# A change to a kernel

A Trainium2 kernel in Tile. Each change is traced through the code before it is run; then its result is given, and at the end why.

## The inputs

From the reference program:

~~~python
D_MODEL = 1024
BATCH = 1
SEQ = 1024
DEPTH = 1
DEC_BATCH = 8
DEC_SEQ = 1
PAST_LEN = 8192
PAGE_SIZE = 128
N_META = 16
D_MIX = D_MODEL
HG_WIDTH = D_MIX // 2
HG_HEAD_DIM = 128
HG_HEADS = HG_WIDTH // HG_HEAD_DIM
HG_CHUNK = 64
SSM_WIDTH = D_MIX - HG_WIDTH
SSM_HEAD_DIM = 64
SSM_HEADS = SSM_WIDTH // SSM_HEAD_DIM
SSM_GROUPS = 2
SSM_STATE = 128
SSM_CHUNK = 128
CONV_WIDTH = 4
CONV_DIM = SSM_WIDTH + 2 * SSM_GROUPS * SSM_STATE
D_FF = 2816
D_IN_PROJ = 4 * HG_WIDTH + SSM_WIDTH + CONV_DIM + SSM_HEADS
SPLITS = (HG_WIDTH, 2 * HG_WIDTH, 3 * HG_WIDTH, 4 * HG_WIDTH,
          4 * HG_WIDTH + SSM_WIDTH, 4 * HG_WIDTH + SSM_WIDTH + CONV_DIM)
EPS = 1e-6
kernel_name = 'hymba_hgrn2_mamba2_macaron_step'
_drawn_inputs = setup_inputs
def setup_inputs(seed: int = 0) -> dict:
    key = jax.random.key(seed)
    ks = jax.random.split(key, 32)
    f32 = jnp.float32
    def nrm(k, shape, scale):
        return scale * jax.random.normal(k, shape, f32)
    L = DEPTH
    dt0 = jnp.exp(jax.random.uniform(ks[20], (L, SSM_HEADS), f32, math.log(1e-3), math.log(1e-1)))
    return {
        'x_prompt': nrm(ks[0], (BATCH, SEQ, D_MODEL), 1.0),
        'x_sample': nrm(ks[1], (DEC_BATCH, DEC_SEQ, D_MODEL), 1.0),
        'state_hgrn': nrm(ks[2], (L, DEC_BATCH, HG_HEADS, HG_HEAD_DIM, HG_HEAD_DIM), 0.3),
        'state_ssm': nrm(ks[3], (L, DEC_BATCH, SSM_HEADS, SSM_HEAD_DIM, SSM_STATE), 0.1),
        'state_conv': nrm(ks[4], (L, DEC_BATCH, CONV_WIDTH - 1, CONV_DIM), 1.0),
        'meta_tokens': nrm(ks[5], (N_META, D_MODEL), 1.0),
        'lb_logits': nrm(ks[6], (L + 1, HG_WIDTH), 0.5),
        'norm_ffn1': 1.0 + nrm(ks[7], (L, D_MODEL), 0.02),
        'w_ffn1_gate': nrm(ks[8], (L, D_MODEL, D_FF), D_MODEL ** -0.5),
        'w_ffn1_up': nrm(ks[9], (L, D_MODEL, D_FF), D_MODEL ** -0.5),
        'w_ffn1_down': nrm(ks[10], (L, D_FF, D_MODEL), D_FF ** -0.5),
        'norm_mix': 1.0 + nrm(ks[11], (L, D_MODEL), 0.02),
        'w_in': nrm(ks[12], (L, D_MODEL, D_IN_PROJ), D_MODEL ** -0.5),
        'hg_norm': 1.0 + nrm(ks[13], (L, HG_WIDTH), 0.02),
        'conv_w': nrm(ks[14], (L, CONV_WIDTH, CONV_DIM), CONV_WIDTH ** -0.5),
        'conv_b': nrm(ks[15], (L, CONV_DIM), 0.01),
        'dt_bias': dt0 + jnp.log(-jnp.expm1(-dt0)),
        'a_log': jnp.log(jax.random.uniform(ks[21], (L, SSM_HEADS), f32, 1.0, 16.0)),
        'd_skip': 1.0 + nrm(ks[16], (L, SSM_HEADS), 0.1),
        'ssm_norm': 1.0 + nrm(ks[17], (L, SSM_WIDTH), 0.02),
        'w_out': nrm(ks[18], (L, D_MIX, D_MODEL), D_MIX ** -0.5),
        'norm_ffn2': 1.0 + nrm(ks[19], (L, D_MODEL), 0.02),
        'w_ffn2_gate': nrm(ks[22], (L, D_MODEL, D_FF), D_MODEL ** -0.5),
        'w_ffn2_up': nrm(ks[23], (L, D_MODEL, D_FF), D_MODEL ** -0.5),
        'w_ffn2_down': nrm(ks[24], (L, D_FF, D_MODEL), D_FF ** -0.5),
        'norm_final': 1.0 + nrm(ks[25], (D_MODEL,), 0.02),
    }
def setup_inputs(seed=0):
    import zlib
    import numpy as np
    out = dict(_drawn_inputs(seed))
    spreads = {}
    factors = {'norm_ffn1': 4.262,
     'hg_norm': 8.0,
     'conv_b': 4.043,
     'ssm_norm': 5.452,
     'norm_ffn2': 8.0,
     'norm_final': 2.804}
    for name, (base, spread) in spreads.items():
        noise = np.random.default_rng([zlib.crc32(name.encode()), seed]).standard_normal(out[name].shape)
        drawn = base * np.exp(spread * noise) if base else spread * noise
        out[name] = __import__('jax').numpy.asarray(drawn.astype(out[name].dtype))
    for name, factor in factors.items():
        out[name] = (out[name] * factor).astype(out[name].dtype)
    return out
~~~

## The kernel

This version passes the check below. Parts that the changes do not touch are left out, as marked.

~~~python
import math
from contextlib import ExitStack
import concourse.bass as bass
import concourse.tile as tile
from concourse import mybir
from concourse.masks import make_identity
from concourse._compat import with_exitstack
F32 = mybir.dt.float32
F32R = mybir.dt.float32r
U8 = mybir.dt.uint8
AF = mybir.ActivationFunctionType
ALU = mybir.AluOpType
# ... lines 13 to 15 left out
D = 1024
KT = D // P
# ... lines 18 to 21 left out
T = TP + NS
DFF = 2816
EPS = 1e-6
Q = T // 4
# ... lines 26 to 35 left out
    def __init__(self, K, tag="s"):
        self.K = K
        self.tag = tag
        self.left = 0
    def tile(self, shape, dt=F32):
        n = 1
        for s in shape[1:]:
            n *= s
        if n > self.left:
            self.cur = self.K.slot(self.tag)
            self.left = SW
        t = self.cur[: shape[0], SW - self.left : SW - self.left + n]
        self.left -= n
        if len(shape) == 3:
            t = t.rearrange("p (a b) -> p a b", a=shape[1])
        elif len(shape) == 4:
            t = t.rearrange("p (a b c) -> p a b c", a=shape[1], b=shape[2])
        return t
class Core:
# ... lines 55 to 60 left out
        self.tmp = ent(tc.tile_pool(name="tmp", bufs=2))
# ... lines 62 to 75 left out
    def slot(self, tag, w=SW, dt=F32):
        t = self.big.tile([P, SW], dt, tag=tag, name=self.uid(tag), bufs=SLOTS[tag])
        return t[:, :w]
    def t(self, w=CW):
        t = self.tmp.tile([P, 2 * Q], F32, tag="t", name=self.uid("t"), bufs=9)
        return t[:, :w]
# ... lines 82 to 87 left out
    def psum(self):
        assert not self.pairs
        return self.acc.tile([P, 512], F32, tag="acc", name=self.uid("acc"))
    def psm(self):
        return self.mis.tile([P, 512], F32, tag="mis", name=self.uid("mis"))
    def pack(self, tag="s"):
        return Pack(self, tag)
    def ws(self, dt=F32R):
        return self.wsp.tile([P, 1024], dt, tag="ws", name=self.uid("ws"))
    def weights(self, ap):
        n, c = 512 // ap.shape[-1], ap.shape[-1]
        out = []
        for part in [ap[:, b] for b in range(ap.shape[1])] if len(ap.shape) == 4 else [ap[:, k : k + n] for k in range(0, ap.shape[1], n)]:
            raw = self.raw()
            self.nc.sync.dma_start(raw.rearrange("p (k c) -> p k c", k=n), part)
            out.append(self.split_w(raw))
        return [[t[:, 512 * i + k * c : 512 * i + k * c + c] for t in out for k in range(n)] for i in range(2)]
    def split_w(self, raw, t=None):
        t = self.ws() if t is None else t
        w = raw.shape[1]
        self.split(raw, t[:, :w], t[:, 512 : 512 + w])
        return t
    def split(self, src, hi, lo):
        self.nc.scalar.copy(hi, src)
        self.nc.vector.tensor_sub(lo, src, hi.bitcast(F32))
    def mm3(self, ps, whi, wlo, xhi, xlo, first, last, more=False):
        mm = self.nc.tensor.matmul
        mm(ps, whi, xhi, start=first, stop=False, skip_group_check=more)
        mm(ps, whi, xlo, start=False, stop=False, skip_group_check=more)
        mm(ps, wlo, xhi, start=False, stop=last, skip_group_check=more)
    def rstd(self, out, ps, w, after=None):
        nc = self.nc
        if after is not None:
            with self.tc.issue_after(after.ins):
                ld = nc.scalar.preload_act_table_set("natural_log_exp_and_others")
            with self.tc.issue_after(ld.ins):
                return self.rstd(out, ps, w)
        r = self.t(w)
# ... lines 126 to 134 stand in the diff
        ld = nc.scalar.preload_act_table_set("natural_log_exp_and_others")
    with K.tc.issue_after(ld.ins):
        parts = [(v[:, s : s + T // 2], r[:, s : s + T // 2]) for s in (0, T // 2)]
        for vp, rp in parts:
            nc.scalar.activation(rp, vp, AF.Ln)
        for vp, rp in parts:
            nc.scalar.activation(rp, rp, AF.Exp, scale=-0.5, bias=K.lna)
        nc.vector.tensor_mul(v, v, r)
        nc.vector.scalar_tensor_tensor(v, v, -1.0, r, ALU.mult, ALU.mult)
        nc.vector.scalar_tensor_tensor(r, v, 3.0 * 2.0 ** (-2.0 / 3.0), r, ALU.add, ALU.mult)
class Norm:
    def __init__(self, K, h, spread=None):
# ... lines 147 to 152 stand in the diff
        return self.rt[q // 2][:, (q % 2) * Q : (q % 2) * Q + Q]
    def add(self, k, q):
        K = self.K
        hs = self.h[k][:, q * Q : q * Q + Q]
        if q not in self.sq:
            self.sq[q] = K.t(Q)
            self.an = K.nc.scalar.activation(self.sq[q], hs, AF.Square)
        else:
# ... lines 161 to 173 stand in the diff
        self.t = None
    def tile(self):
        if self.t is None:
            self.t = self.K.slot("u", T)
        return self.t
    def quarter(self, q):
        return self.tile()[:, q * Q : q * Q + Q]
    def lanes(self, n, cs):
        return self.tile().rearrange("p (c n t) -> p n c t", c=2, n=2)[:, n, cs]
def new_x(K):
    K.xhi, K.xlo = ([K.slot("u", T, F32R) for k in range(KT)] for i in range(2))
def plain_x(K, norm, wcol, q):
    cs = slice(q * Q, q * Q + Q)
    xn = {}
    def job(k):
        if k < KT:
            xn[k] = K.t(Q)
            K.nc.vector.scalar_tensor_tensor(xn[k], norm.h[k][:, cs], wcol[:, k : k + 1], norm.r(q), ALU.mult, ALU.mult)
            K.nc.scalar.copy(K.xhi[k][:, cs], xn[k])
        if k > 0:
            K.nc.vector.tensor_sub(K.xlo[k - 1][:, cs], xn[k - 1], K.xhi[k - 1][:, cs].bitcast(F32))
    return [lambda k=k: job(k) for k in range(KT + 1)]
ORDER = (1, 6, 2, 5, 7, 3, 4)
class Blocks:
    def __init__(self, K, half):
        self.K, self.half = K, half
        self.b, self.op = {}, {}
    def new(self, p):
        self.b[p] = self.K.slot("u", T)
        return self.b[p]
    def scaled(self, h, wcol, ps):
        for p in ps:
            k0, n = {1: (0, 0), 7: (0, 1), 2: (4, 0), 3: (4, 1)}[p]
            q = 2 * self.half + n
            t = self.new(p)
            for k in range(4):
                self.K.nc.scalar.activation(t[:, k * Q : k * Q + Q], h[k0 + k][:, q * Q : q * Q + Q], AF.Identity, scale=wcol[:, k0 + k : k0 + k + 1])
    def sum_(self, p):
# ... lines 212 to 215 left out
    def cast(self, p):
        hi = self.K.slot("u", T, F32R)
        self.op[p] = hi, None
        self.K.nc.scalar.copy(hi, self.b[p])
    def low(self, p):
        hi = self.op[p][0]
        lo = self.K.slot("u", T, F32R)
        self.op[p] = hi, lo
        self.K.nc.vector.tensor_sub(lo, self.b[p], hi.bitcast(F32))
def proj(K, wh, wl, evac, chunks=(0, 1, 2)):
    for c in chunks:
        c0, w = CHUNKS[c]
        ps = K.psum()[:, :w]
# ... lines 229 to 235 left out
class Steps:
    def __init__(self):
        self.steps = []
        self.at = {}
    def before(self, i, fn):
        self.at.setdefault(max(i, 0), []).append(fn)
    def add(self, mm, post=None):
# ... lines 243 to 253 left out
class Left:
    def __init__(self, K, srcs, n):
        self.K, self.n = K, n
# ... lines 257 to 261 left out
    def sum_(self, p):
        x, y, op = {5: (7, 4, ALU.add), 6: (5, 1, ALU.subtract), 7: (1, 7, ALU.subtract), 3: (2, 6, ALU.subtract)}[p]
# ... lines 264 to 266 left out
    def hi(self, p):
        self.w[p] = self.K.ws()
        self.K.nc.scalar.copy(self.w[p][:, : self.n * P], self.raw[p])
    def lo(self, p):
        w, t = self.n * P, self.w[p]
        self.K.nc.vector.tensor_sub(t[:, 512 : 512 + w], self.raw[p], t[:, :w].bitcast(F32))
    def split(self, p):
        self.hi(p)
        self.lo(p)
    def plan(self, S, s0, late, sums):
        for ps, ds, fn in (
            ((1, 7, 4, 2), (-11, -11, -10, -10), self.load),
            ((5, 6, 7, 3), [d + sums for d in (-7, -7, -6, -5)], self.sum_),
            (ORDER, [2 * i - 4 + late for i in range(7)], self.hi),
            (ORDER, [2 * i - 3 + late for i in range(7)], self.lo),
# ... lines 282 to 284 left out
def product(K, ps, w, op, n, first, last, more=False):
    for k in range(n):
        ks = slice(k * Q, k * Q + Q)
        wh, wl = (w[:, o + k * P : o + k * P + P] for o in (0, 512))
        K.mm3(ps, wh, wl, op[0][:, ks], op[1][:, ks], first and k == 0, last and k == n - 1, more)
class Unit:
    def __init__(self, K, w, ops, n, post):
        self.K, self.w, self.ops, self.n, self.post = K, w, ops, n, post
        self.ps = {}
    def bank(self, p, cs, mis):
        b = {2: 1, 3: 5, 4: 7}.get(p, p)
        if (b, cs) not in self.ps:
            K = self.K
            if len(cs) == 2:
                self.ps[b, cs] = K.psum2()[:, :, :Q]
            else:
                self.ps[b, cs] = (K.psm() if mis and b == 7 else K.psum())[:, None, :Q]
        return self.ps[b, cs]
    def step(self, S, p, c, cs, mis=False):
# ... lines 304 to 307 left out
        S.add(mm, (lambda: self.post(p, slice(cs[0], cs[-1] + 1), self.bank(p, cs, mis))) if c == cs[-1] else None)
# ... lines 309 to 314 left out
def pair(K, S, wg, wu, f, ops, spread, hid, late_r, first=None):
# ... lines 316 to 321 left out
    def temp(n, cs):
        if n not in tm:
            tm[n] = halves(K.t(2 * Q))
        return tm[n][:, cs]
    def times_r(n, i, cs, src=None):
        t = temp(n, cs)
        nc.vector.tensor_mul(t, t if src is None else src, spread.lanes(i, cs))
# ... lines 329 to 361 left out
    def product_(n, cs):
# ... lines 363 to 365 left out
        nc.vector.tensor_mul(halves(hid[0][:, n * 2 * Q : n * 2 * Q + 2 * Q])[:, cs], temp(f"g{n}", cs), temp(f"u{n}", cs))
    if not first:
        left.plan(S, s0, int(f == 1), 3 * int(f == 1))
        Unit(K, left.w, [o.op for o in ops], 4, post).both(S)
        return
    late = {}
    def post_first(p, cs, b):
        if p == 5:
            late[p] = b
        else:
            post(p, cs, b)
            if p == 6:
                post(5, cs, late[5])
# ... lines 379 to 390 left out
class Hidden:
    def __init__(self, K):
        self.K = K
        self.d = {p: K.dram.tile([P, 2, FP, Q], F32, name=K.uid("hd")) for p in ORDER}
    def jobs(self, S, i, hid, e0, e1):
        K = self.K
        t, b = {}, {}
        def block(n):
            return hid[n // 2][0][:, n % 2 * 2 * Q : n % 2 * 2 * Q + 2 * Q]
        def val(p):
            return b[p] if p in b else block({1: 0, 12: 1, 2: 2, 3: 3}[p])
        def sub(p, x, y):
# ... lines 403 to 405 left out
            o = (p in (6, 4)) * 2 * Q
            b[p] = t[s][:, o : o + 2 * Q]
# ... lines 408 to 411 left out
        for at, args in zip((e0 + 1, *(e1 + k for k in ks)), ((5, 12, 1), (6, 3, 5), (7, 3, 12), (4, 2, 6))):
            S.before(at, lambda args=args: sub(*args))
            S.before(at + 2, lambda p=args[0]: store(p))
        for at, p in ((e0 + 2, 1), (e1 + 1, 3), (e1 + 2, 2)):
            S.before(at, lambda p=p: store(p))
    def load(self, S, p, at):
        K = self.K
        op = [{}, {}]
        def load(g, c):
            i, n = GROUPS[g]
            op[c][g] = K.slot("u", n * Q, F32R), K.slot("u", n * Q, F32R)
            K.nc.sync.dma_start(op[c][g][1].bitcast(F32), self.d[p][:, c, i : i + n].rearrange("p n t -> p (n t)"))
        def hi(g, c):
            hi, lo = op[c][g]
            K.nc.scalar.copy(hi, lo.bitcast(F32))
        def lo(g, c):
            hi, lo = op[c][g]
            K.nc.vector.tensor_sub(lo, lo.bitcast(F32), hi.bitcast(F32))
        for (g, c), l, s in zip([(g, c) for g in range(3) for c in range(2)], *at):
            S.before(l, lambda g=g, c=c: load(g, c))
            S.before(s, lambda g=g, c=c: hi(g, c))
            S.before(s + 1, lambda g=g, c=c: lo(g, c))
        return op
def down(K, S, wdv, hidden, src, h, after):
    nc = K.nc
    s0 = len(S.steps)
    hs = []
    sums, w = {}, {}
    def tiles(j):
        for _ in range(2):
            h.append(K.slot("s", T))
            hs.append(h[-1].rearrange("p (c n t) -> p c n t", c=2, n=2))
    def residual(o, at):
        box = []
        def load():
            box.append(K.slot("u", T))
            nc.sync.dma_start(box[0], src(o))
        S.before(at - 8, load)
# ... lines 450 to 456 stand in the diff
            i, o = {11: (0, 0), 12: (1, 0), 21: (0, 1), 22: (1, 1)}[a]
            raw[a] = K.raw(n * P)
            nc.sync.dma_start(raw[a].rearrange("p (k c) -> p k c", k=n), wdv[:, 2 * i0 + i : 2 * (i0 + n) : 2, (2 * j + o) * P : (2 * j + o) * P + P])
        def val(x):
            return raw[x] if x in raw else sums[j, g]
        def sum_(x, y, op):
            if p == 5:
                if (j % 2, g) == (0, 0):
                    sums["slots"] = [K.slot("u", 1024) for _ in range(3)]
                sums[j, g] = sums["slots"][g][:, j % 2 * 512 : j % 2 * 512 + n * P]
            nc.vector.tensor_tensor(raw[22] if p == 7 else sums[j, g], val(x), val(y), op)
        def hi():
            src = val({1: 11, 7: 22, 4: 22, 2: 12}.get(p, 0))
            w[p, j, g] = K.ws() if tag is None else K.slot(tag, 1024, F32R)
            nc.scalar.copy(w[p, j, g][:, : n * P], src)
            box.append(src)
        def lo():
            t = w[p, j, g]
            nc.vector.tensor_sub(t[:, 512 : 512 + n * P], box[0], t[:, : n * P].bitcast(F32))
        box = []
        for a in {1: (11,), 5: (21, 22), 6: (11,), 7: (22,), 3: (12,), 4: (22,), 2: (12,)}[p]:
            S.before(b - 13, lambda a=a: load(a))
# ... lines 479 to 486 stand in the diff
        if p == 1:
            tiles(j)
            for i in range(2):
                for n in range(2):
                    nc.scalar.mul(hs[2 * j + i][:, cs, n], b, 0.5)
            return
        for i, n in {5: ((0, 1), (1, 1)), 6: ((0, 1), (1, 0), (1, 1)), 7: ((1, 0), (1, 1)), 3: ((0, 1),), 4: ((1, 0),), 2: ((0, 0),)}[p]:
            t = hs[2 * j + i][:, cs, n]
            nc.vector.scalar_tensor_tensor(t, b, 0.5, t, ALU.mult, ALU.add)
        for i, n in {3: ((0, 1), (1, 1)), 4: ((1, 0),), 2: ((0, 0),)}.get(p, ()):
            if then:
                for c in range(cs.start, cs.stop):
                    then(2 * j + i, 2 * c + n)
    for a, p in enumerate(DORDER):
        b = s0 + 24 * a
        if a == 0:
            at = [b + k for k in (-14, -11, -11, -9, -9, -7)], [b + k for k in (-8, -7, -6, -5, -4, -2)]
        else:
            at = [b - 22 + 3 * m for m in range(6)], [b - 16 + 3 * m for m in range(6)]
        op = hidden.load(S, p, at)
        if a < 6:
            for j in range(KT // 2):
                box = []
                for g in range(3):
                    pieces(p, j, g, b + 6 * j + 2 * g, None)
                    for c in range(2):
                        def mm(p=p, j=j, g=g, c=c, op=op, box=box):
                            if not box:
                                box.append(K.psum2()[:, :, :Q])
                            matmuls(p, j, g, c, op, box[0][:, c])
                        S.add(mm, (lambda p=p, j=j, box=box: post(p, j, slice(0, 2), box[0])) if (g, c) == (2, 1) else None)
        else:
            S.before(b, lambda: K.banks(1))
# ... lines 520 to 526 stand in the diff
                    for g in range(3):
                        def mm(p=p, j=j, g=g, c=c, op=op, box=box):
                            if not box:
                                box.append(K.psum()[:, :Q])
                            matmuls(p, j, g, c, op, box[0])
                        S.add(mm, (lambda p=p, j=j, c=c, box=box: post(p, j, slice(c, c + 1), box[0][:, None])) if g == 2 else None)
def ffn(K, wg, wu, wd, ops, spread, src, first, after, late_r):
    NF = DFF // P
    wgv = wg.rearrange("(k p) c -> p k c", p=P)
    wuv = wu.rearrange("(k p) c -> p k c", p=P)
    wdv = wd.rearrange("(f p) c -> p f c", p=P)
    E = mybir.EngineType
    with K.tc.manual_schedule(engines={E.PE, E.DVE, E.Activation, E.SP}):
        S = Steps()
        S.before(14, lambda: K.banks(2))
        hidden = Hidden(K)
        for i in range(NF // 2):
            hid, e = [], []
            for f in (2 * i, 2 * i + 1):
                hid.append([])
                pair(K, S, wgv, wuv, f, ops, spread, hid[-1], late_r, first if f == 0 else None)
                e.append(len(S.steps))
            hidden.jobs(S, i, hid, *([late_r + 6, max(late_r + 7, e[1])] if i == 0 else e))
        h = []
        down(K, S, wdv, hidden, src, h, after)
        S.run()
    return h
def constants(K, a):
    nc = K.nc
    cst = K.const
    K.ident = cst.tile([P, P], F32, name="ident")
    make_identity(nc, K.ident)
    K.ones = {}
    for n in (1, D):
        K.ones[n] = cst.tile([P, P], F32, name=f"ones{n}")
        nc.vector.memset(K.ones[n], 1.0 / n)
    K.eps = cst.tile([P, 1], F32, name="eps")
    nc.vector.memset(K.eps, EPS)
    K.lna = cst.tile([P, 1], F32, name="lna")
    nc.vector.memset(K.lna, -math.log(2.0) / 3.0)
def parameters(K, a):
# ... lines 568 to 578 left out
    K.col = K.const.tile([P, n - 8], F32, name="col")
    K.pc = {name: K.col[:, o - 8 : o - 8 + r] for name, (o, r) in off.items()}
    K.pc["norm_ffn1"] = first
    def columns(dst, src):
        m = src.shape[0]
        ps = K.psm()
# ... lines 585 to 587 left out
def constants_mix(K, a):
    nc = K.nc
    cst = K.const
    K.st = K.pack()
    K.tri = cst.tile([P, P], F32, name="tri")
    nc.gpsimd.affine_select(K.tri, K.ones[1], pattern=[[1, P]], compare_op=ALU.is_ge, fill=0.0, base=0, channel_multiplier=-1)
    K.mid = cst.tile([P, 32], U8, name="mid")
    for r in range(0, P, 32):
        nc.gpsimd.tensor_copy(K.mid[r : r + 32], K.ident[r : r + 32, r : r + 32])
    K.mask = {}
    for m in LEVELS[:5]:
# ... lines 599 to 601 left out
        on = K.ones[1][:, :64].rearrange("p (b i) -> p b i", i=m)
        nc.gpsimd.affine_select(fv, on, pattern=[[-2 * m, nb], [0, m]], compare_op=ALU.is_ge, fill=0.0, base=0, channel_multiplier=1)
# ... lines 604 to 607 left out
        K.mask[m] = u
# ... lines 609 to 613 left out
    nc.scalar.activation(e[:, 0:8], e[:, 0:8], AF.Exp)
    nc.vector.tensor_add(e[:, 8:12], e[:, 0:4], e[:, 4:8])
    nc.vector.reciprocal(e[:, 8:12], e[:, 8:12])
    K.lb = cst.tile([P, 4], F32, name="lb")
    K.oml = cst.tile([P, 4], F32, name="oml")
    nc.vector.tensor_mul(K.lb, e[:, 0:4], e[:, 8:12])
    nc.vector.tensor_scalar(K.oml, K.lb, -1.0, 1.0, ALU.mult, ALU.add)
    K.dtb = K.st.tile([P, 8])
    nc.sync.dma_start(K.dtb, a["dt_bias"].to_broadcast([P, 8]))
    K.an = K.st.tile([P, 8])
    nc.sync.dma_start(K.an, a["a_log"].to_broadcast([P, 8]))
    nc.scalar.activation(K.an, K.an, AF.Exp)
    nc.vector.tensor_scalar_mul(K.an, K.an, -1.0)
    K.dcol = K.st.tile([P, 4])
    for hf in range(2):
        nc.sync.dma_start(K.dcol[64 * hf : 64 * hf + 64, :], a["d_skip"].rearrange("l (j f) -> f l j", f=2)[hf].to_broadcast([64, 4]))
    K.sel16 = cst.tile([16, 8], F32, name="sel16")
    s2 = K.sml.tile([16, 8], F32, tag="s2", name="s2", bufs=1)
    nc.gpsimd.affine_select(K.sel16, K.ones[1][:16, :8], pattern=[[-1, 8]], compare_op=ALU.is_equal, fill=0.0, base=0, channel_multiplier=1)
    nc.gpsimd.affine_select(s2, K.ones[1][:16, :8], pattern=[[-1, 8]], compare_op=ALU.is_equal, fill=0.0, base=-8, channel_multiplier=1)
# ... lines 634 to 641 left out
class Input:
    def __init__(self, K, a, wcol, ops, spread):
        self.K, self.wcol, self.ops, self.spread = K, wcol, ops, spread
# ... lines 645 to 647 left out
        self.tiles = [(2 * Q * c + t0, min(P, 2 * Q - t0)) for c in range(2) for t0 in range(0, 2 * Q, P)]
        self.st = K.sml.tile([P, 3, 10], F32, tag="st0", name="st0", bufs=1)
        K.nc.vector.memset(self.st, 1.0)
        self.d = K.dram.tile([D, T], F32, name="xT")
    def load(self, *tiles):
        a = self.a
        parts = [(0, NM, a["meta_tokens"]), (NM, TP, a["x_prompt"][0]), (TP, T, a["x_sample"].rearrange("b s d -> (b s) d"))]
        for i in tiles:
            t0, n = self.tiles[i]
            self.x[i] = self.K.slot("s" if n == P else "u", w=D)[:n]
# ... lines 658 to 661 left out
    def place(self, i):
        K = self.K
        t0, n = self.tiles[i]
        m = 4 if n == P else 8
        ps = {}
        for b in range(0, KT, m):
            ps[b] = K.psm()
            for k in range(m):
                K.nc.tensor.transpose(ps[b][:, k * n : k * n + n], self.x[i][:, (b + k) * P : (b + k + 1) * P], K.ident[:n, :n])
        def parts(b):
            src = ps[4 * b // m * m].rearrange("p (k t) -> p k t", t=n) if n == P else ps[0][:, : KT * n].rearrange("p (k t) -> p k t", t=n)[:, 4 * b : 4 * b + 4]
            for q in range(4):
                c0, c1 = max(t0, q * Q), min(t0 + n, q * Q + Q)
                if c0 < c1:
                    yield q, slice(c0 - q * Q, c1 - q * Q), src[:, :, c0 - t0 : c1 - t0]
        def scaled(b):
            for q, cs, src in parts(b):
                w = self.wcol[:, 4 * b : 4 * b + 4, None].broadcast_to([P, 4, cs.stop - cs.start])
                K.nc.vector.tensor_tensor(self.block(b, q)[:, :, cs], src, w, ALU.mult)
# ... lines 681 to 683 left out
        return scaled, raw
    def place_k(self, k):
        K = self.K
        ps = K.psm()
        for i in range(4):
            K.nc.tensor.transpose(ps[:, i * P : i * P + P], self.x[5 + i][:, k * P : k * P + P], K.ident)
        for q, c0, c1 in ((2, 0, Q), (3, Q, 4 * P)):
            K.nc.scalar.activation(self.block(k // 4, q)[:, k % 4, : c1 - c0], ps[:, c0:c1], AF.Identity, scale=self.wcol[:, k : k + 1])
# ... lines 692 to 704 left out
        self.K.nc.scalar.activation(self.x[i], self.x[i], AF.Square, accum_out=self.st[:n, 0, i : i + 1])
    def store(self, half, bs=(0, 1)):
        dv = self.d.rearrange("(b k p) t -> b p k t", p=P, b=2)
        for q in (2 * half, 2 * half + 1):
            for b in bs:
                self.K.nc.sync.dma_start(dv[b][:, :, q * Q : q * Q + Q], self.raw[b, q])
    def rms(self):
        K = self.K
        token_rstd(K, *(self.st[:, j] for j in range(3)))
        self.diag = K.slot("u", T)
        for i, (t0, n) in enumerate(self.tiles):
            K.nc.scalar.activation(self.diag[:, t0 : t0 + n], K.ident[:, :n], AF.Identity, scale=self.st[:, 1, i : i + 1])
    def spread_r(self, q):
        K = self.K
        ps = K.psm()[:, :Q]
        K.nc.tensor.matmul(ps, K.ones[1], self.diag[:, q * Q : q * Q + Q], start=True, stop=True)
        K.nc.scalar.copy(self.spread.quarter(q), ps)
# ... lines 722 to 724 left out
def token_sqrt(K, v, r):
    K.nc.vector.tensor_scalar(v, v, 1.0 / D, EPS, ALU.mult, ALU.add)
    K.nc.scalar.activation(r, v, AF.Sqrt)
def token_newton(K, v, r, q):
# ... lines 729 to 732 left out
    nc.vector.tensor_scalar(q, q, -0.5, 1.5, ALU.mult, ALU.add)
    nc.vector.tensor_mul(r, r, q)
def ssm_project(K, a, o):
# ... lines 736 to 746 left out
        ps = K.psum()
# ... lines 748 to 751 left out
    sc = K.slot("u", w=D)[:24]
    nc.sync.dma_start(sc, a["state_conv"].rearrange("l b j c -> (l b j) c"))
    ps = K.psm()
# ... lines 755 to 758 left out
    K.xs = []
# ... lines 760 to 769 left out
    def conv(k, rt):
# ... lines 771 to 773 left out
        nc.vector.tensor_scalar(act[:, :TP], rt[:, 0:TP], cw[0], cb, ALU.mult, ALU.add)
        nc.vector.tensor_scalar(act[:, TP:T], sb[:, k, :, 0], cw[0], cb, ALU.mult, ALU.add)
        for j in range(1, 4):
            nc.vector.scalar_tensor_tensor(act[:, :TP], rt[:, j : j + TP], cw[j], act[:, :TP], ALU.mult, ALU.add)
            sj = sb[:, k, :, j] if j < 3 else rt[:, 3 + TP : 3 + T]
            nc.vector.scalar_tensor_tensor(act[:, TP:T], sj, cw[j], act[:, TP:T], ALU.mult, ALU.add)
        nc.scalar.activation(act, act, AF.Silu)
        K.xs.append(act)
        pr = K.psm()
# ... lines 783 to 787 left out
    proj_first(K, [unit(k) for k in range(3)])
# ... lines 789 to 793 left out
def ssm_decay(K, dtT):
    nc = K.nc
    ps = K.psm()
# ... lines 797 to 802 left out
    K.dt = small("dt")
# ... lines 804 to 810 left out
    nc.vector.tensor_scalar(u, x, -1.0, None, ALU.mult)
    nc.vector.tensor_tensor(u, u, x, ALU.min)
    nc.scalar.activation(u, u, AF.Exp)
# ... lines 814 to 817 left out
    nc.vector.tensor_scalar(q, z2, 2.0 / 17, 2.0 / 15, ALU.mult, ALU.add)
# ... lines 819 to 825 left out
    nc.vector.tensor_mul(da.rearrange("p (c h) -> p c h", h=8), K.dt.rearrange("p (c h) -> p c h", h=8), K.an[:, None, :].broadcast_to([P, 10, 8]))
    K.da = da
    pc_ = K.psm()
    nc.tensor.matmul(pc_[:, 0:64], K.tri, da[:, 0:64], start=True, stop=True)
    nc.tensor.matmul(pc_[:16, 64:72], K.tri[:16, :16], da[:16, 64:72], start=True, stop=True)
    nc.tensor.matmul(pc_[:, 128:192], K.ones[1], da[:, 0:64], start=True, stop=True)
    nc.tensor.matmul(pc_[:, 192:200], K.ones[1][:16], da[:16, 64:72], start=True, stop=True)
    K.cum = small("cum")
# ... lines 834 to 838 left out
    K.wdec = small("wdec")
    nc.vector.tensor_sub(K.wdec[:, 0:72], last[:, 0:72], K.cum[:, 0:72])
    nc.vector.tensor_scalar_min(K.wdec[:, 0:72], K.wdec[:, 0:72], 0.0)
    nc.scalar.activation(K.wdec[:, 0:72], K.wdec[:, 0:72], AF.Exp)
    nc.vector.tensor_mul(K.wdec[:, 0:72], K.wdec[:, 0:72], K.dt[:, 0:72])
    K.ecl = small("ecl")
    nc.scalar.activation(K.ecl[:, 0:72], last[:, 0:72], AF.Exp)
    pt = K.psm()
# ... lines 847 to 849 left out
    K.cumd = K.dram.tile([72, P], F32, name="cumd")
    nc.sync.dma_start(K.cumd, ct)
def ssm_scan(K, a, o):
# ... lines 853 to 858 left out
    for c, (t0, n) in enumerate(CT):
# ... lines 860 to 868 left out
        px = K.psm()
# ... lines 870 to 877 left out
        pb = K.psm()
# ... lines 879 to 884 left out
        for hh in range(8):
            nc.scalar.activation(mt[:n, hh, :n], mt[:n, hh, :n], AF.Relu, scale=-1.0, bias=K.cum[:n, 8 * c + hh : 8 * c + hh + 1])
        nc.scalar.activation(mt[:n, :, :n], mt[:n, :, :n], AF.Exp, scale=-1.0)
        for g in range(2):
            nc.vector.tensor_mul(mt[:n, 4 * g : 4 * g + 4, :n], mt[:n, 4 * g : 4 * g + 4, :n], cbm[:n, g, None, :n].broadcast_to([n, 4, n]))
        py = K.psm()
# ... lines 891 to 894 left out
        if c > 0:
            nc.scalar.activation(ec[:, :, :n], ec[:, :, :n], AF.Exp)
            pi = K.psm()
# ... lines 898 to 901 left out
        for j in range(4):
            yj = ec[:, j, :n] if c > 0 else pyv[:, j, :n]
            nc.vector.scalar_tensor_tensor(xs[j][:, cs], xs[j][:, cs], K.dcol[:, j : j + 1], yj, ALU.mult, ALU.add)
        ps = K.psm()
# ... lines 906 to 914 left out
    pf = K.psm()
# ... lines 916 to 920 left out
    K.y = xs
def ssm_samples(K, a, o):
# ... lines 923 to 930 left out
    pd = K.psm()
# ... lines 932 to 935 left out
    pe = K.psm()
# ... lines 937 to 942 left out
    nc.scalar.activation(dec, pev[:, :, 1], AF.Exp)
    for j in range(4):
        nc.vector.tensor_mul(dx[:, j], pev[:, j, 0], xs[j][:, TP:T])
    pr = K.psm()
# ... lines 947 to 968 left out
    def output(b):
        sb, rows = state.pop(b)
        junk = K.t(4 * P).rearrange("p (j n) -> p j n", j=4)
        for j in range(4):
            nc.vector.tensor_tensor_reduce(junk[:, j], sb[:, j], rows[:, 2 + j // 2], 1.0, 0.0, ALU.mult, ALU.add, ys[:, j, b : b + 1])
# ... lines 974 to 979 left out
    def skip():
        for j in range(4):
            nc.vector.scalar_tensor_tensor(xs[j][:, TP:T], xs[j][:, TP:T], K.dcol[:, j : j + 1], ys[:, j], ALU.mult, ALU.add)
# ... lines 983 to 988 left out
        def ev(c0, w, ps, y=K.y[i]):
# ... lines 990 to 996 left out
def ssm_norm(K, g, tag):
# ... lines 998 to 1003 left out
    for c0, w in CHUNKS:
        cs = slice(c0, c0 + w)
        ps = K.psm()[:, :w]
        nc.tensor.matmul(ps, K.ones[1], v[:, cs], start=True, stop=True)
        an = nc.scalar.activation(v[:, cs], ps, AF.Identity, scale=1.0 / 256, bias=K.eps)
    rstd_wide(K, v, r, an)
    for i in range(2):
        y = K.y[2 * g + i]
        nc.vector.scalar_tensor_tensor(y, y, K.pc["ssm_norm"][:, 2 * g + i : 2 * g + i + 1], r, ALU.mult, ALU.mult)
def hgrn_project(K, a, hd, which, jobs=3):
# ... lines 1014 to 1020 left out
    def ev_f(c0, w, ps):
        f, k = out["f"][:, c0 : c0 + w], out["k"][:, c0 : c0 + w]
        nc.scalar.activation(k, ps, AF.Sigmoid, scale=-1.0)
        nc.scalar.activation(f, ps, AF.Sigmoid)
        nc.vector.tensor_scalar(f, f, oml, lb, ALU.mult, ALU.add)
        nc.vector.tensor_scalar(k, k, oml, None, ALU.mult)
# ... lines 1027 to 1056 left out
def hgrn_scan(K, a, o, hd, u):
# ... lines 1058 to 1060 left out
        return K.sml.tile([r, w], F32, tag=tag, name=K.uid(tag), bufs=1)
# ... lines 1062 to 1064 left out
    for half in range(2):
        ps = K.psm()
        for i in range(4):
            t0 = 512 * half + P * i
            nc.tensor.transpose(ps[:, i * P : (i + 1) * P], v[:, t0 : t0 + P], K.ident)
        nc.scalar.copy(vt[:, 512 * half : 512 * half + 512], ps)
    ps = K.psm()
# ... lines 1072 to 1090 left out
    s8 = K.psm()
    ps = K.psm()
# ... lines 1093 to 1100 left out
    for li, m in enumerate(LEVELS):
        nb = 64 // m
        w = TP if m < 16 else 1024
        ps = K.psm()
# ... lines 1105 to 1124 left out
        if m < 16:
            q8 = qf[:, 1024:TP].rearrange("p (b s i) -> p b s i", s=2, i=m)
            nc.tensor.matmul(s8[:16, 8 * li : 8 * li + 8], kg[:, 1024:TP], q8[:, :, 1], start=True, stop=True)
            nc.vector.copy_predicated(p8.rearrange("p (b s i) -> p b s i", s=2, i=m)[:, :, 1], K.mask[m][:16, 0:8].rearrange("p (b i) -> p b i", i=m), s8[:16, 8 * li : 8 * li + 8].rearrange("p (b i) -> p b i", i=m))
# ... lines 1129 to 1141 left out
    for half in range(2):
        ps = K.psm()
        for i in range(4):
            t0 = 512 * half + P * i
            nc.tensor.transpose(ps[:, i * P : (i + 1) * P], kg[:, t0 : t0 + P], K.ident)
        nc.scalar.copy(kt[:, 512 * half : 512 * half + 512], ps)
    ps = K.psm()
# ... lines 1149 to 1152 left out
    for part in range(3):
        pu = K.psm()
# ... lines 1155 to 1159 left out
        for c in cc:
# ... lines 1161 to 1164 left out
            else:
                fc = fe[:, c : c + 1] if c < 8 else f16[:, 64:65]
                nc.vector.scalar_tensor_tensor(dst, ss[:, c - 1], fc, pu[:, i * P : (i + 1) * P], ALU.mult, ALU.add)
    nc.sync.dma_start(o["hgrn_prompt"][0, 0, hd], s9)
    pieces = []
    for half in range(2):
        po = K.psm()
        for i in range(4):
            c = 4 * half + i
# ... lines 1174 to 1177 left out
        pieces.append((po, 512 * half, 512))
    po8 = K.psm()
# ... lines 1180 to 1194 left out
    pieces.append((po8, 1024, 24))
    return pieces
def hgrn_out(K, hd, pieces, g, tag):
    nc = K.nc
    v, r = K.slot(tag, w=T), K.slot(tag, w=T)
    for ps, c0, w in pieces:
        cs = slice(c0, c0 + w)
        nc.scalar.activation(v[:, cs], ps[:, :w], AF.Square)
        nc.vector.scalar_tensor_tensor(g[:, cs], ps[:, :w], K.pc["hg_norm"][:, hd : hd + 1], g[:, cs], ALU.mult, ALU.mult)
    for ps, c0, w in pieces:
        cs = slice(c0, c0 + w)
        pr = K.psm()
        nc.tensor.matmul(pr[:, :w], K.ones[1], v[:, cs], start=True, stop=True)
        an = nc.scalar.activation(v[:, cs], pr[:, :w], AF.Identity, scale=1.0 / P, bias=K.eps)
    rstd_wide(K, v, r, an)
    nc.vector.tensor_mul(g, g, r)
def out_proj(K, a, h, part, ops, half, after=None):
    wv = a["w_out"][0].rearrange("(b s k p) c -> s p b k c", p=P, s=2, b=2)[part]
    for u in range(4):
        wh, wl = K.weights(wv[:, :, :, u * 256 : (u + 1) * 256])
        for ot in (2 * u, 2 * u + 1):
            os_ = slice((ot % 2) * P, (ot % 2) * P + P)
            for q in (2 * half, 2 * half + 1):
                cs = slice(q * Q, q * Q + Q)
                ps = K.psum()[:, :Q]
                for k in range(4):
                    hi, lo = ops[k]
                    K.mm3(ps, wh[k][:, os_], wl[k][:, os_], hi[:, cs], lo[:, cs], k == 0, k == 3)
# ... lines 1223 to 1228 left out
class Final:
    def __init__(self, K, o, h, nf, i):
        self.K, self.o, self.h, self.nf, self.i = K, o, h, nf, i
        self.t0, self.n = P * i, min(P, T - P * i)
    def begin(self):
        K, n = self.K, self.n
        self.st = K.sml.tile([P, 4], F32, tag="ssq", name=K.uid("ssq"))
        self.yt = K.slot("u", D)
        self.ps = []
        for b in range(2):
            ps = K.psm()
            for k in range(4):
                K.nc.tensor.transpose(ps[:n, k * P : (k + 1) * P], self.h[4 * b + k][:, self.t0 : self.t0 + n], K.ident)
            K.nc.scalar.activation(self.yt[:n, 512 * b : 512 * b + 512], ps[:n], AF.Square, accum_out=self.st[:n, b : b + 1])
            self.ps.append(ps)
# ... lines 1244 to 1247 left out
    def end(self):
        n, st, nf = self.n, self.st, self.nf[0]
        token_newton(self.K, st[:n, 0:1], st[:n, 2:3], st[:n, 3:4])
        for b in range(2):
            qs = slice(512 * b, 512 * b + 512)
            self.K.nc.vector.scalar_tensor_tensor(self.yt[:n, qs], self.ps[b][:n], st[:n, 2:3], nf[:n, qs], ALU.mult, ALU.mult)
        store_tokens(self.K, self.o, self.i, self.yt)
class LastFinal:
    def __init__(self, K, o, h, nf, tiles):
        self.K, self.o, self.h, self.nf, self.tiles = K, o, h, nf, tiles
# ... lines 1258 to 1261 left out
    def first(self):
        K = self.K
        self.st = K.sml.tile([P, 6, 3], F32, tag="ssl", name="ssl", bufs=1)
        self.yt = [K.slot("u", D) for i in self.tiles]
        for j, i in enumerate(self.tiles):
            ps = K.psm()
# ... lines 1268 to 1271 left out
    def second(self):
        K, st = self.K, self.st
        self.ps = [K.psum(), K.psum(), K.psm()]
# ... lines 1275 to 1281 left out
    def third(self):
        K, st = self.K, self.st
# ... lines 1284 to 1288 left out
        for j, i in enumerate(self.tiles):
            yt, r = self.yt[j], st[:, 4, j : j + 1]
            K.nc.scalar.activation(yt[:, :512], yt[:, :512], AF.Identity, scale=r)
            K.nc.vector.scalar_tensor_tensor(yt[:, 512:], self.ps[j], r, self.nf[0][:, 512:], ALU.mult, ALU.mult)
            store_tokens(K, self.o, i, yt)
@with_exitstack
def body(ctx, tc, a, o):
    nc = tc.nc
    K = Core(ctx, tc)
    constants(K, a)
    columns1, columns = parameters(K, a)
    wn1, wnm, wn2 = K.pc["norm_ffn1"], K.pc["norm_mix"], K.pc["norm_ffn2"]
    hsp = K.dram.tile([D, T], F32, name="hspill")
    ops = [Blocks(K, i) for i in range(2)]
    spread = Spread(K)
    x = Input(K, a, wn1, ops, spread)
    def before(S, i, *fns):
        for fn in fns:
            S.before(i, (lambda fn=fn: fn[0](*fn[1:])))
    def first1(S, w):
# ... lines 1309 to 1317 left out
        for i in range(2):
            scaled, raw = x.place(i)
            for fn in (scaled, raw):
                fn(0)
                fn(1)
        w.hi(1)
        scaled, raw2 = x.place(2)
        scaled(0)
        o.cast(1)
        scaled(1)
        raw2(0)
        raw2(1)
        scaled, raw3 = x.place(3)
        scaled(0)
        o.low(1)
        scaled(1)
        w.lo(1)
        w.hi(2)
        o.cast(2)
        scaled, raw4 = x.place(4)
        scaled(0)
        scaled(1)
# ... lines 1340 to 1343 left out
        x.square(4)
        o.low(2)
        w.lo(2)
        o.sum_(5)
        def tail():
            scaled, raw = x.place(9)
            for fn in (scaled, raw):
                fn(0)
                fn(1)
        before(S, 1, (o.cast, 5), (w.sum_, 5), (w.hi, 5), (o.sum_, 6), (x.store, 0), (columns,), (x.place_k, 0))
        before(S, 2, (o.low, 5), (o.cast, 6), (w.lo, 5), (w.sum_, 6), (w.hi, 6), (x.place_k, 1))
        before(S, 3, (o.low, 6), (o.sum_, 7), (w.lo, 6), (o.cast, 7), (w.sum_, 7), (w.sum_, 3), (w.hi, 7), (x.place_k, 2))
        before(S, 4, (o.low, 7), (w.lo, 7), (o.cast, 3), (w.hi, 3), (x.place_k, 3), (tail,))
        before(S, 5, (o.low, 3), (w.lo, 3), (e.cast, 1), (e.sum_, 5), (x.store, 1, (0,)), (x.place_k, 4), (x.place_k, 5))
        before(S, 6, (e.low, 1), (e.cast, 5), (o.sum_, 4), (x.place_k, 6))
        before(S, 7, (x.place_k, 7), (e.cast, 2), (e.low, 5), (e.low, 2), (e.sum_, 6), (x.store, 1, (1,)), (o.cast, 4))
        before(S, 8, (e.cast, 6), (o.low, 4), (e.sum_, 7), (e.low, 6), (e.cast, 7))
        before(S, 9, (e.sum_, 4), (e.low, 7), (e.cast, 3), (x.square, 9))
        before(S, 10, (e.low, 3), (e.cast, 4), (w.hi, 4), (w.lo, 4), (x.square, 0), (x.square, 1))
        before(S, 11, (e.low, 4), (x.square, 2))
        for i, n in enumerate((3, 5, 6, 7, 8)):
            before(S, 12 + i, (x.square, n))
        before(S, 18, (x.rms,))
        before(S, 22, *((x.spread_r, q) for q in range(4)))
        return 1, 2, 5, 6, 7, 3, 4
    def from1(o):
        return x.d[o * P : (o + 1) * P, :]
    def after1(S, h, e3, e0, e1):
        nm = Norm(K, h)
        def x_mix(q):
            jobs.extend(plain_x(K, nm, wnm, q))
        jobs = []
        def some(n):
            for _ in range(n):
                if jobs:
                    jobs.pop(0)()
        def spill(half):
            cs = slice(half * 2 * Q, half * 2 * Q + 2 * Q)
# ... lines 1382 to 1388 stand in the diff
        S.before(e0 + 2, lambda: x_mix(1))
        S.before(e0 + 3, lambda: spill(0))
        for i in range(3, 12):
            S.before(e0 + i, lambda: some(2))
        for q in (2, 3):
            if q == 2:
                S.before(e1, lambda: nm.end(2))
            S.before(e1, lambda q=q: x_mix(q))
        S.before(e1, lambda: some(99))
        S.before(e1, lambda: spill(1))
        return nm.add
    ffn(K, a["w_ffn1_gate"][0], a["w_ffn1_up"][0], a["w_ffn1_down"][0], ops, spread, from1, first1, after1, 26)
    constants_mix(K, a)
    md = K.dram.tile([D // 2, T], F32, name="mspill")
    def spill(i, t):
        nc.sync.dma_start(md[i * P : (i + 1) * P, :], t)
    def split_spilled(i):
        hi, lo = K.slot("u", T, F32R), K.slot("u", T, F32R)
        nc.sync.dma_start(lo.bitcast(F32), md[i * P : (i + 1) * P, :])
        nc.scalar.copy(hi, lo.bitcast(F32))
        nc.vector.tensor_sub(lo, lo.bitcast(F32), hi.bitcast(F32))
        return hi, lo
    ssm_project(K, a, o)
    K.jobs = ssm_samples(K, a, o)
    ssm_scan(K, a, o)
    nc.sync.dma_start(o["conv_sample"][0, :, 0:2, :], a["state_conv"][0, :, 1:3, :])
    kept = []
    for hd in range(NH):
        u = hgrn_project(K, a, hd, "qfv", 4 if hd == 0 else 3)
        pieces = hgrn_scan(K, a, o, hd, u)
        if hd < 2:
            ssm_gate(K, a, hd)
            ssm_norm(K, hd, "s")
        if hd == 0:
            for i in range(2):
                spill(2 + i, K.y[i])
        if hd == 3:
            opa = [split_spilled(i) for i in range(4)]
        u.update(hgrn_project(K, a, hd, "g"))
        hgrn_out(K, hd, pieces, u["g"], "s" if hd < 3 else "u")
# ... lines 1429 to 1440 left out
    for t in kept:
        hi, lo = K.slot("u", T, F32R), K.slot("u", T, F32R)
        K.split(t, hi, lo)
        opb.append((hi, lo))
    spread2 = Spread(K)
    nf2 = Norm(K, h, spread2)
    hd2 = [K.dram.tile([P, T], F32, name=K.uid("hd")) for k in range(KT)]
    def keep2(half):
        for k in range(KT):
            cs = slice(half * 2 * Q, half * 2 * Q + 2 * Q)
            nc.sync.dma_start(hd2[k][:, cs], h[k][:, cs])
    def after2(k, q):
        nf2.add(k, q)
        if k == KT - 1 and q < 2:
            nf2.end(q)
            if q == 1:
                keep2(0)
    out_proj(K, a, h, 1, opb, 0, after2)
    out_proj(K, a, h, 0, opa, 1)
    out_proj(K, a, h, 1, opb, 1, after2)
    ops2 = [Blocks(K, i) for i in range(2)]
    def first2(S, w):
        o, e = ops2
        for p in (1, 7, 4, 2):
            w.load(p)
        o.scaled(h, wn2, (1, 7))
        o.cast(1)
        o.sum_(5)
        o.scaled(h, wn2, (2, 3))
        o.cast(5)
        o.low(1)
        o.cast(2)
        o.sum_(6)
        o.low(5)
        o.cast(6)
        o.low(2)
        o.sum_(7)
        o.cast(7)
        o.low(6)
        o.sum_(4)
        o.cast(3)
        o.low(7)
        o.cast(4)
        o.low(3)
        o.low(4)
        for p in (5, 6, 7, 3):
            w.sum_(p)
        w.split(1)
        w.split(5)
        e.scaled(h, wn2, (1, 7))
        e.cast(1)
        e.sum_(5)
        e.low(1)
        e.cast(5)
# ... lines 1495 to 1512 stand in the diff
        nf = []
        def norm_w():
            nf.append(K.slot("u", D))
            nc.sync.dma_start(nf[0], a["norm_final"][None, :].to_broadcast([P, D]))
        S.before(e3, norm_w)
        for i, at in ((3, e3 + 6), (7, e3 + 11), (8, e3 + 16), (0, e0 + 1), (1, e0 + 3), (2, e0 + 5)):
            f = Final(K, o, h, nf, i)
            S.before(at, f.begin)
            S.before(at + 2, f.root)
            S.before(at + 3, f.end)
        last = LastFinal(K, o, h, nf, (4, 5, 6))
        S.before(e1 - 5, last.first)
        S.before(e1 - 2, last.second)
        S.before(e1, last.third)
        return None
    ffn(K, a["w_ffn2_gate"][0], a["w_ffn2_up"][0], a["w_ffn2_down"][0], ops2, spread2, lambda o: hd2[o], first2, after3, 14)
_INS = [
    "x_prompt", "x_sample", "state_hgrn", "state_ssm", "state_conv", "meta_tokens", "lb_logits", "norm_ffn1",
    "w_ffn1_gate", "w_ffn1_up", "w_ffn1_down", "norm_mix", "w_in", "hg_norm", "conv_w", "conv_b", "dt_bias",
    "a_log", "d_skip", "ssm_norm", "w_out", "norm_ffn2", "w_ffn2_gate", "w_ffn2_up", "w_ffn2_down", "norm_final",
]
_OUTS = [
    ("y_prompt", (1, SEQ, D)),
    ("y_sample", (NS, 1, D)),
    ("hgrn_prompt", (1, 1, NH, P, P)),
    ("ssm_prompt", (1, 1, 8, 64, P)),
    ("conv_prompt", (1, 1, 3, D)),
    ("hgrn_sample", (1, NS, NH, P, P)),
    ("ssm_sample", (1, NS, 8, 64, P)),
    ("conv_sample", (1, NS, 3, D)),
]
def kernel(**inputs):
    import numpy as _np
    import concourse.bacc as _bacc
    import concourse.tile as _tile
    from concourse.bass_utils import run_bass_kernel_spmd as _run
    nc = _bacc.Bacc("TRN2", target_bir_lowering=False, num_devices=1, dynamic_dma_scratch_size=1024)
# ... lines 1550 to 1560 left out
~~~

## The check

Each version is built for the chip and then run in the instruction-level simulator with its race detector on. The run must end, and the outputs must be finite and agree with the reference within bounds. A version can fail by a data race, a semaphore race, a deadlock, NaN or inf, wrong values, a read of memory that it has not written, or a refusal by the build. The simulator fills memory that was never written with NaN and refuses most reads of bytes that still belong to an earlier tile. Tile gives a tile its slot at its first write; tiles of one tag take their slots in the order in which the code first writes them, while other ready work may be reordered; a deadlock over slots is found when the kernel is built.

## Change 1, to the kernel above

~~~diff
--- before.py
+++ after.py
@@ -126,9 +126,11 @@
         q = self.t(w)
         nc.scalar.activation(q, ps, AF.Ln, bias=self.eps)
         nc.scalar.activation(r, q, AF.Exp, scale=-0.5, bias=self.lna)
-        nc.vector.scalar_tensor_tensor(q, r, -1.0, r, ALU.mult, ALU.mult)
-        nc.vector.scalar_tensor_tensor(q, ps, EPS, q, ALU.add, ALU.mult)
-        nc.vector.scalar_tensor_tensor(out, q, 3.0 * 2.0 ** (-2.0 / 3.0), r, ALU.add, ALU.mult)
+        def newton():
+            nc.vector.scalar_tensor_tensor(q, r, -1.0, r, ALU.mult, ALU.mult)
+            nc.vector.scalar_tensor_tensor(q, ps, EPS, q, ALU.add, ALU.mult)
+            nc.vector.scalar_tensor_tensor(out, q, 3.0 * 2.0 ** (-2.0 / 3.0), r, ALU.add, ALU.mult)
+        return newton
 def rstd_wide(K, v, r, after):
     nc = K.nc
     with K.tc.issue_after(after.ins):
@@ -147,6 +149,7 @@
         self.K, self.h, self.spread = K, h, spread
         self.rt = {}
         self.sq = {}
+        self.newton = {}
     def r(self, q):
         if self.spread:
             return self.spread.quarter(q)
@@ -161,13 +164,35 @@
             t = K.t(Q)
             self.an = K.nc.scalar.activation(t, hs, AF.Square)
             K.nc.gpsimd.tensor_add(self.sq[q], self.sq[q], t)
-    def end(self, q, table=True):
+    def begin(self, q, table=True):
         K = self.K
         if not self.spread and q // 2 not in self.rt:
             self.rt[q // 2] = K.t(2 * Q)
         ps = K.psm()
         K.nc.tensor.matmul(ps[:, :Q], K.ones[D], self.sq[q], start=True, stop=True)
-        K.rstd(self.r(q), ps[:, :Q], Q, self.an if table else None)
+        self.newton[q] = K.rstd(self.r(q), ps[:, :Q], Q, self.an if table else None)
+    def end(self, q):
+        self.begin(q)
+        self.finish(q)
+    def finish(self, q):
+        self.newton[q]()
+    def begin_half(self, half):
+        K = self.K
+        nc = K.nc
+        ps = [K.psm()[:, :Q] for i in range(2)]
+        r, l = K.t(2 * Q), K.t(2 * Q)
+        for i in range(2):
+            nc.tensor.matmul(ps[i], K.ones[D], self.sq[2 * half + i], start=True, stop=True)
+            nc.scalar.activation(l[:, i * Q : i * Q + Q], ps[i], AF.Ln, bias=K.eps)
+        nc.scalar.activation(r, l, AF.Exp, scale=-0.5, bias=K.lna)
+        def newton():
+            nc.vector.scalar_tensor_tensor(l, r, -1.0, r, ALU.mult, ALU.mult)
+            for i in range(2):
+                li = l[:, i * Q : i * Q + Q]
+                nc.vector.scalar_tensor_tensor(li, ps[i], EPS, li, ALU.add, ALU.mult)
+            out = self.spread.tile()[:, half * 2 * Q : half * 2 * Q + 2 * Q]
+            nc.vector.scalar_tensor_tensor(out, l, 3.0 * 2.0 ** (-2.0 / 3.0), r, ALU.add, ALU.mult)
+        self.newton[half, half] = newton
 class Spread:
     def __init__(self, K):
         self.K = K
@@ -450,7 +475,7 @@
         S.before(at, lambda: nc.vector.tensor_add(h[o], h[o], box[0]))
     for o in range(KT):
         residual(o, s0 + 74 + 5 * o)
-    def pieces(p, j, g, b, tag):
+    def pieces(p, j, g, b, tag, late=0):
         i0, n = GROUPS[g]
         raw = {}
         def load(a):
@@ -479,8 +504,8 @@
         if p in (5, 6, 7, 3):
             x, y = {5: (21, 22), 6: (0, 11), 7: (22, 0), 3: (12, 0)}[p]
             S.before(b - 9, lambda: sum_(x, y, ALU.add if p == 5 else ALU.subtract))
-        S.before(b - 8, hi)
-        S.before(b - 7, lo)
+        S.before(b - 8 + late, hi)
+        S.before(b - 7 + late, lo)
     def matmuls(p, j, g, c, op, ps):
         product(K, ps, w[p, j, g], op[c][g], GROUPS[g][1], g == 0, g == 2)
     def post(p, j, cs, b):
@@ -520,7 +545,7 @@
             then = after(S, h, b - 48 + 24, b + 12, b + 24)
             for j in range(KT // 2):
                 for g in range(3):
-                    pieces(p, j, g, b + 3 * j + g, None if j < 2 else "u")
+                    pieces(p, j, g, b + 3 * j + g, None if j < 2 else "u", (0, 0, 1, 2, 3, 4)[3 * j + g] if j < 2 else 0)
             for c in range(2):
                 for j in range(KT // 2):
                     box = []
@@ -1382,7 +1407,8 @@
             for k in range(KT):
                 nc.sync.dma_start(hsp[k * P : (k + 1) * P, cs], h[k][:, cs])
         for q in (1, 3):
-            S.before(e3 + q + 7, lambda q=q: nm.end(q))
+            S.before(e3 + q + 7, lambda q=q: nm.begin(q))
+            S.before(e3 + q + 9, lambda q=q: nm.finish(q))
         S.before(e0, lambda: new_x(K))
         S.before(e0 + 2, lambda: nm.end(0))
         S.before(e0 + 2, lambda: x_mix(0))
@@ -1495,18 +1521,17 @@
         w.split(2)
         e.low(5)
         w.split(6)
-        e.scaled(h, wn2, (2,))
         w.split(7)
         w.split(3)
-        e.scaled(h, wn2, (3,))
-        before(S, 1, (e.cast, 2), (e.sum_, 6))
-        before(S, 2, (e.cast, 6))
-        before(S, 4, (e.low, 2), (e.sum_, 7))
+        before(S, 1, (e.scaled, h, wn2, (2,)))
+        before(S, 2, (e.scaled, h, wn2, (3,)), (e.cast, 2))
+        before(S, 3, (e.sum_, 6), (e.low, 2), (nf2.begin_half, 1))
+        before(S, 4, (e.cast, 6), (e.sum_, 7))
         before(S, 5, (e.low, 6), (e.cast, 7))
-        before(S, 6, (e.sum_, 4), (e.low, 7))
-        before(S, 7, (e.cast, 3))
+        before(S, 6, (e.low, 7), (e.sum_, 4), (e.cast, 3))
+        before(S, 7, (nf2.finish, (1, 1)))
         before(S, 8, (e.low, 3), (e.cast, 4))
-        before(S, 9, (nf2.end, 2), (nf2.end, 3, False), (w.hi, 4))
+        before(S, 9, (w.hi, 4))
         before(S, 10, (e.low, 4), (keep2, 1), (w.lo, 4))
         return 1, 5, 2, 6, 7, 3, 4
     def after3(S, h, e3, e0, e1):
~~~

### Trace

1. Hunks in order.
 - `rstd`: its three VectorE instructions become a returned closure `newton`. Touched: tag "t" tiles `r` and `q`, and the PSUM tile `ps`.
 - `Norm`: gains a dict `newton`, `begin`, `finish`, `end` without `table`, and `begin_half` (two "mis" banks, two "t" tiles).
 - `pieces`: gains `late`, shifting `hi` and `lo`. Touched: raw and ws slots.
 - Last pass of `down`: `late` is 0,0,1,2,3,4 for j < 2.
 - `after1`: `nm.end(q)` for q = 1, 3 becomes `begin` at e3+q+7 and `finish` at e3+q+9.
 - `first2`: `e.scaled` for 2 and 3 moves to steps 1 and 2, the casts and sums are re-timed, and the norm of half 1 runs at steps 3 and 7 instead of 9.

2. Does every `rstd` caller still run the Newton step? The only printed caller is `begin`, which stores `self.newton[q] = K.rstd(...)`. With `after` set, the nested call is `return self.rstd(out, ps, w)`, so the closure passes out. `end` calls `self.begin(q)` then `self.finish(q)`. Printed uses of `end` are `nm.end(0)`, `nm.end(2)` and `nf2.end(q)`, none with a second argument, and the old `nf2.end, 3, False` is removed. For `begin_half(1)` the key is `self.newton[half, half]`, that is (1,1), and `before` calls `fn[0](*fn[1:])`, so `finish((1, 1))` finds it.

3. `begin`/`finish` in `after1`. Registration order is begin(1) at e3+8, finish(1) at e3+10, begin(3) at e3+10, finish(3) at e3+12. At e3+10, finish(1) runs before begin(3), so only one `r`,`q` pair is held at once. Are `sq[1]` and `sq[3]` whole by then? Posts of p = 3 feed `then(2 * j + i, 2 * c + n)` with n = 1, giving q = 1 and 3 for every k. Were any feed missing, the old `end` at e3+8 would have needed the same data at the same matmul, and that matmul has not moved.

4. "t" slots there, nine. Between begin(1) and finish(1): sq[0..3] is four (sq[1] goes after its matmul), `r` and `q` two, one `add` temporary: seven. finish(1) writes `rt[0]`: eight at most. Around begin(3): sq[0], sq[2], sq[3], rt[0], `r`, `q`, one temporary: seven; rt[1] makes eight. An `add` temporary is released by its GpSimd add, which does not depend on any Newton step. No slot cycle. Readers: `x_mix(1)` runs at e0+2 = e3+38, long after finish(3) at e3+12.

5. `begin_half(1)` operands. Both matmuls write `ps[i]` of Q = T/4 columns, each in its own bank with `start=True, stop=True`. Ln goes into half i of `l`; i = 0 and 1 cover all 2Q columns before Exp reads them. `K.t(2 * Q)` equals the tile width. In the closure the first instruction writes l from r; the second reads one PSUM operand `ps[i]` and one SBUF operand, legal for VectorE; the third writes 2Q columns of the spread tile from `half * 2 * Q` = 2Q, which are quarters 2 and 3. Arithmetic: l = -r², then (ps+EPS)·l, then (l + 3·2^(-2/3))·r, the same as `rstd`. The bias `K.eps` in Ln and `K.lna` in Exp match too.

6. Is the table set right without `preload_act_table_set`? The Trainium skill's ScalarE page states that a function missing from the active set returns wrong values silently, but that a compiler pass places a load before each activation needing one. `ssm_decay` issues Exp with no preload in the printed lines. The preload is a timing choice.

7. `begin_half` data order. `sq[2]` and `sq[3]` are completed by `out_proj(K, a, h, 1, opb, 1, after2)`, traced before ffn2. `spread2` was first written by `nf2.end(0)` and `nf2.end(1)`. The half-1 lanes are consumed with `late_r` = 14; the finish at 7 is earlier than the former 9.

8. PSUM "mis" banks. Two are held from step 3 to 7, and `Unit.bank` may put b = 7 in `psm()` from step 4 (order 1,5,2,6,7,3,4) to p = 4 at step 12. That makes three. The pool's `bufs` is left out. But `hgrn_scan` returns `pieces` with two `po` and one `po8`, all `psm`, all held into `hgrn_out`, which reads them only afterwards; so at least three exist. The second half's bank 7 comes at step 10, after the finish. No cycle follows. Engines are kept apart by bank: the PE is done with `ps[i]` before Ln, and Tile serialises same-bank accesses of two engines within a tile.

9. "t" slots in ffn2. Before: sq[2], sq[3] lived to step 9, then further pairs were added. Now four tiles at step 3, two until 7, none after. Occupancy is lower from step 7 to step 9.

10. `first2` order. `scaled(2)` at step 1, `scaled(3)` and `cast(2)` at 2, `sum_(6)` and `low(2)` at 3: both blocks exist first. Then cast 6, sum 7; low 6, cast 7; low 7, sum 4, cast 3; low 3, cast 4; low 4 at step 10. Second-half products run at steps 6 to 11 and 13: block 2 at 8, 6 at 9, 7 at 10, 3 at 11, 4 at 13, each after its low (3, 5, 6, 8, 10). The body of `Blocks.sum_` is left out; relative to its neighbours only `low(7)` against `sum_(4)` and `low(2)` against `cast(6)` swapped, and a low taken earlier than a sum cannot see a later overwrite.

11. "u" slots. Before step 0 two block tiles fewer are taken. `cast(3)` moves from 7 to 6: by then products 1,5,2,6,7,3 of the first half are emitted, leaving o's pair for 4, ten tiles of e's five pairs, block 3, sum 4 and the new hi. That is below the starting load of fourteen o operands plus e's first blocks and pairs.

12. `late`. Index 5: load at b-8, hi at b+1, lo at b+2, first product at b+5. Index 2: hi b-5, lo b-4, used b+2. Index 0 is unchanged. ws first writes remain 0 to 5 in order. Does holding raws longer deadlock? At b-2 indices 3 to 11 may be live, nine against about seven; the raw pool size is left out. Taking only six slots: load 9 waits for lo 3 at b-2, load 10 for lo 4 at b, load 11 for lo 5 at b+2, while their hi come at b+1, b+2, b+3. Each release precedes the need. The operand loads from `hidden.load` end at b-7, ahead of loads 7 to 11 on SP, so none is trapped behind a stalled load 9. Only a stall results.

13. Weighing: no fault found. The riskiest access is the delayed read of `ps[i]` in the half closure at step 7; the bank stays owned until then, and the three banks implied by `pieces` close it. The residue of doubt is slot counts in left-out lines. The forecast is a pass.

Verdict before the run: it passes the check (chance of passing: 86 in 100).

### Result

The version passed the check. It also gave the right result on a Trainium2 chip.

## Why change 1 passed

A near version deadlocked:

~~~text
DeadlockException: Deadlock detected!
Tile t_1960_15396 (needed by I-15397, InstTensorTensor from kernel.py::353) is waiting for a slot of tag 't' of pool 'tmp' (bufs=9); all of that tag's slots are held by t_1934_15279, t_1939_15318, t_1943_15327, t_1944_15328, t_1946_15333, t_1947_15334, t_1951_15354, t_1952_15356, t_1957_15378.
If the tiles on a line above must be live at the same time, raise bufs= for their tag or give some of them another tag.
  line 1565, in kernel: with _tile.TileContext(nc) as tc:
~~~

From that version to this one:

~~~diff
--- before.py
+++ after.py
@@ -177,4 +177,21 @@
     def finish(self, q):
         self.newton[q]()
+    def begin_half(self, half):
+        K = self.K
+        nc = K.nc
+        ps = [K.psm()[:, :Q] for i in range(2)]
+        r, l = K.t(2 * Q), K.t(2 * Q)
+        for i in range(2):
+            nc.tensor.matmul(ps[i], K.ones[D], self.sq[2 * half + i], start=True, stop=True)
+            nc.scalar.activation(l[:, i * Q : i * Q + Q], ps[i], AF.Ln, bias=K.eps)
+        nc.scalar.activation(r, l, AF.Exp, scale=-0.5, bias=K.lna)
+        def newton():
+            nc.vector.scalar_tensor_tensor(l, r, -1.0, r, ALU.mult, ALU.mult)
+            for i in range(2):
+                li = l[:, i * Q : i * Q + Q]
+                nc.vector.scalar_tensor_tensor(li, ps[i], EPS, li, ALU.add, ALU.mult)
+            out = self.spread.tile()[:, half * 2 * Q : half * 2 * Q + 2 * Q]
+            nc.vector.scalar_tensor_tensor(out, l, 3.0 * 2.0 ** (-2.0 / 3.0), r, ALU.add, ALU.mult)
+        self.newton[half, half] = newton
 class Spread:
     def __init__(self, K):
@@ -1509,9 +1526,9 @@
         before(S, 1, (e.scaled, h, wn2, (2,)))
         before(S, 2, (e.scaled, h, wn2, (3,)), (e.cast, 2))
-        before(S, 3, (e.sum_, 6), (e.low, 2), (nf2.begin, 2), (nf2.begin, 3, False))
+        before(S, 3, (e.sum_, 6), (e.low, 2), (nf2.begin_half, 1))
         before(S, 4, (e.cast, 6), (e.sum_, 7))
         before(S, 5, (e.low, 6), (e.cast, 7))
         before(S, 6, (e.low, 7), (e.sum_, 4), (e.cast, 3))
-        before(S, 7, (nf2.finish, 2), (nf2.finish, 3))
+        before(S, 7, (nf2.finish, (1, 1)))
         before(S, 8, (e.low, 3), (e.cast, 4))
         before(S, 9, (w.hi, 4))
~~~

The place that could most easily break is tag `t` of pool `tmp` (`bufs=9`) during ffn2. `finish` is split from the norm's start, so `r` and `l` stay held from step 3 to step 7 while the pair code takes its own temporaries.

`r, l = K.t(2 * Q), K.t(2 * Q)` keeps it right. One full-width pair serves both quarters. With `sq[2]` and `sq[3]` that is four tiles at step 3 and two after the matmuls. `begin_half` takes no `rt` tile.

The near version ran `(nf2.begin, 2), (nf2.begin, 3, False)`. Each takes an `r` in `rstd` and a `q`, so four tiles are held until `(nf2.finish, 2), (nf2.finish, 3)` at step 7. Its message lists nine holders of `t` and an `InstTensorTensor` waiting for a tenth, likely one in the left-out lines of `pair`, traced before step 7. VectorE's order is fixed by `manual_schedule`, so the Newton steps that would release the four tiles come behind the waiting instruction.

The rule comes from the message and the printed `bufs=9`: tiles that must live together may not exceed the tag's slots. The message does not say which holders are the norm's.

The trace in hindsight. The forecast was right. Step 9 decided it: "four tiles at step 3, two until 7" recounts correctly, as `sq[2]`, `sq[3]`, `r`, `l`. It never added the pair temporaries against nine, though, and part of `pair` is left out. Step 13 ranked the delayed read of `ps[i]` as riskiest; the near run broke on tag `t` instead.

No step's conclusion is false. Step 12 misnames two waits, though: lo 6 comes at b-1, before lo 4 at b, so with six slots taken from a free pool load 10 would wait for lo 6 and load 11 for lo 4, both earlier than stated. The recounts in steps 3, 4, 8, 10, 11 and 12 hold: e3+38, at most eight `t` tiles, bank 7 at step 10, nine raws at b-2 against seven.

Step 8 infers the `mis` size, step 12 assumes six raw slots, and steps 10 and 11 lean on the left-out `Blocks.sum_`. The pass settles these slot doubts for the build, and the chip run gave right values.

To carry over. When a computation is split into a start and a delayed finish under a fixed engine order, count every tile of the tag held across the gap, together with the temporaries written in between, against `bufs`. Joining two narrow pairs into one full-width pair halves what the gap holds.
